# A change to a kernel

A Trainium2 kernel in Tile. Each change is traced through the code before it is run; then its result is given, and at the end why.

## The inputs

From the reference program:

~~~python
D_MODEL = 1024
BATCH = 1
SEQ = 1024
DEPTH = 2
N_META = 16
CHUNK = 64
N_PAD = (-N_META) % CHUNK
DN_HEADS = 4
DN_HEAD_DIM = 128
DN_WIDTH = DN_HEADS * DN_HEAD_DIM
SC_GROUPS = 4
SC_WIDTH = D_MODEL - DN_WIDTH
MIX_WIDTH = DN_WIDTH + SC_WIDTH
DN_CONV = 3
SC_CONV = 3
D_FF = ((-(-8 * D_MODEL // 3) + 255) // 256) * 256
RMS_EPS = 1e-6
L2_EPS = 1e-6
IN_SIZES = (3 * DN_WIDTH, DN_WIDTH, 2 * DN_HEADS, 2 * DN_HEADS, SC_WIDTH, SC_WIDTH, SC_WIDTH)
IN_WIDTH = 4 * DN_WIDTH + 4 * DN_HEADS + 3 * SC_WIDTH
kernel_name = "hymba_gdn_shortconv_encoder"
_drawn_inputs = setup_inputs
def setup_inputs(seed: int = 0) -> dict:
    key = jax.random.key(seed)
    ks = jax.random.split(key, 16)
    f32 = jnp.float32
    x = jax.random.normal(ks[0], (BATCH, SEQ, D_MODEL), f32)
    meta_tokens = jax.random.normal(ks[1], (N_META, D_MODEL), f32)
    norm1_w = 1.0 + 0.01 * jax.random.normal(ks[2], (DEPTH, D_MODEL), f32)
    w_in = jax.random.normal(ks[3], (DEPTH, D_MODEL, IN_WIDTH), f32) * D_MODEL ** -0.5
    conv_qkv_w = jax.random.normal(ks[4], (DEPTH, DN_CONV, 3 * DN_WIDTH), f32) * DN_CONV ** -0.5
    a_log = jnp.log(jax.random.uniform(ks[5], (DEPTH, 2, DN_HEADS), f32, minval=1.0, maxval=16.0))
    dt = jnp.exp(jax.random.uniform(ks[6], (DEPTH, 2, DN_HEADS), f32,
                                    minval=math.log(1e-3), maxval=math.log(1e-1)))
    dt_bias = dt + jnp.log(-jnp.expm1(-dt))
    dn_norm_w = 1.0 + 0.01 * jax.random.normal(ks[7], (DEPTH, DN_HEAD_DIM), f32)
    sc_conv_w = jax.random.normal(ks[8], (DEPTH, SC_CONV, SC_WIDTH), f32) * SC_CONV ** -0.5
    w_out = jax.random.normal(ks[9], (DEPTH, MIX_WIDTH, D_MODEL), f32) * MIX_WIDTH ** -0.5
    norm2_w = 1.0 + 0.01 * jax.random.normal(ks[10], (DEPTH, D_MODEL), f32)
    w_gate_up = jax.random.normal(ks[11], (DEPTH, D_MODEL, 2 * D_FF), f32) * D_MODEL ** -0.5
    w_down = jax.random.normal(ks[12], (DEPTH, D_FF, D_MODEL), f32) * D_FF ** -0.5
    final_norm_w = 1.0 + 0.01 * jax.random.normal(ks[13], (D_MODEL,), f32)
    return {"x": x, "meta_tokens": meta_tokens, "norm1_w": norm1_w, "w_in": w_in,
            "conv_qkv_w": conv_qkv_w, "a_log": a_log, "dt_bias": dt_bias,
            "dn_norm_w": dn_norm_w, "sc_conv_w": sc_conv_w, "w_out": w_out,
            "norm2_w": norm2_w, "w_gate_up": w_gate_up, "w_down": w_down,
            "final_norm_w": final_norm_w}
def setup_inputs(seed=0):
    import zlib
    import numpy as np
    out = dict(_drawn_inputs(seed))
    spreads = {}
    factors = {'meta_tokens': 2.865,
     'norm1_w': 3.116,
     'dn_norm_w': 8.0,
     'norm2_w': 6.153,
     'final_norm_w': 5.486}
    for name, (base, spread) in spreads.items():
        noise = np.random.default_rng([zlib.crc32(name.encode()), seed]).standard_normal(out[name].shape)
        drawn = base * np.exp(spread * noise) if base else spread * noise
        out[name] = __import__('jax').numpy.asarray(drawn.astype(out[name].dtype))
    for name, factor in factors.items():
        out[name] = (out[name] * factor).astype(out[name].dtype)
    return out
~~~

## The kernel

This version passes the check below. Parts that the changes do not touch are left out, as marked.

~~~python
from contextlib import ExitStack
import concourse.bass as bass
import concourse.tile as tile
from concourse import mybir
from concourse._compat import with_exitstack
F32 = mybir.dt.float32
F32R = mybir.dt.float32r
BF16 = mybir.dt.bfloat16
AF = mybir.ActivationFunctionType
ALU = mybir.AluOpType
DEPTH = 2
D = 1024
KT = 8
NMETA = 16
L = 1040
H = 4
HD = 128
FT = 22
EPS = 1e-6
NEG = -1e30
C_ID, C_UT, C_LT, C_NF, C_NB, C_SEL, C_SEL2, C_MISC = 0, 128, 256, 384, 512, 640, 704, 720
C_W = 724
P_L = 65
P_N1, P_N2, P_CV, P_SC, P_DN = 0, 8, 16, 52, 64
P_W = 2 * P_L + 8
FULL = [(0, 348), (348, 694), (694, 1040)]
TAIL = [(16, 528), (528, 1040)]
FIN = [(16, 528), (528, 784), (784, 1040)]
GROUPS = [list(range(0, 6)), list(range(6, 12)), list(range(12, 17)), list(range(17, 22))]
@with_exitstack
def trunk(ctx: ExitStack, tc: tile.TileContext, xT, w_in, w_ba, w_out, w_gu, w_dn,
          par_d, alog_d, dtb_d, cst_d, eye_d, out):
    nc = tc.nc
    sb = ctx.enter_context(tc.tile_pool(name="sb", bufs=1))
    wp = ctx.enter_context(tc.tile_pool(name="wp", bufs=3))
    dram = ctx.enter_context(tc.tile_pool(name="dram", bufs=1, space=bass.MemoryType.DRAM))
    psacc = ctx.enter_context(tc.tile_pool(name="psacc", bufs=3, space=bass.MemoryType.PSUM))
    psa = ctx.enter_context(tc.tile_pool(name="psa", bufs=5, space=bass.MemoryType.PSUM))
    cnt = [0]
    def nm(p):
        cnt[0] += 1
        return f"{p}_{cnt[0]}"
    def big(tag, dt=F32):
        return sb.tile([128, 4, L], dt, tag=tag, name=nm(tag))
    def row(tag, dt=F32, bufs=1):
        return sb.tile([128, L], dt, tag=tag, bufs=bufs, name=nm(tag))
    def t2k(tag):
        return sb.tile([128, 4, 128], F32, tag="ck2", bufs=5, name=nm(tag))
    def c4k(tag="c"):
        return sb.tile([128, L], F32, tag="c", bufs=2, name=nm(tag))
    def pa(p=128):
        return psa.tile([128, 512], F32, tag="a", name=nm("pa"))
    def pacc():
        return psacc.tile([128, 512], F32, tag="acc", name=nm("acc"))
    def at_prio(p):
        tc.cur_priority = p
    mm = nc.tensor.matmul
    act = nc.scalar.activation
    tt = nc.vector.tensor_tensor
    stt = nc.vector.scalar_tensor_tensor
    ts = nc.vector.tensor_scalar
    ptt = nc.gpsimd.tensor_tensor
    dma = nc.sync.dma_start
    ident = sb.tile([128, 128], F32, name="ident")
    utri = sb.tile([128, 128], F32, name="utri")
    ltri = sb.tile([128, 128], F32, name="ltri")
    sel = sb.tile([128, 8, 8], F32, name="sel")
    sel2 = sb.tile([32, 16], F32, name="sel2")
    misc = sb.tile([128, 4], F32, name="misc")
    par = sb.tile([128, P_W], F32, name="par")
# ... lines 71 to 78 left out
    ones = sb.tile([128, 128], F32, name="ones")
    nc.vector.memset(ones, 1.0)
    epsc = sb.tile([128, 1], F32, name="epsc")
    nc.vector.memset(epsc, EPS)
    onec = sb.tile([128, 1], F32, name="onec")
    nc.vector.memset(onec, 1.0)
    identb = sb.tile([128, 128], BF16, name="identb")
    negm = [sb.tile([128, 128], BF16, name="negf"), sb.tile([128, 128], BF16, name="negb")]
    ctmp = c4k()
    dma(ctmp[:, 0:256], cst_d[:, C_NF:C_NF + 256])
    nc.vector.tensor_copy(identb, ident)
    nc.vector.tensor_copy(negm[0], ctmp[:, 0:128])
    nc.vector.tensor_copy(negm[1], ctmp[:, 128:256])
    alog = sb.tile([128, 2, 8], F32, name="alog")
    dtb = sb.tile([128, 2, 8], F32, name="dtb")
    dma(alog, alog_d.partition_broadcast(128))
    dma(dtb, dtb_d.partition_broadcast(128))
    def wload(src, nk, m=128):
        res = []
        for k0 in range(0, nk, 4):
            kk = min(4, nk - k0)
            raw = wp.tile([128, 4, 128], F32, tag="raw", bufs=2, name=nm("raw"))
            hi = wp.tile([128, 4, 128], F32R, tag="whi", name=nm("whi"))
            lo = wp.tile([128, 4, 128], F32R, tag="wlo", name=nm("wlo"))
            dma(raw[:, 0:kk, :], src[:, k0:k0 + kk, :])
            act(out=hi[:, 0:kk, :], in_=raw[:, 0:kk, :], func=AF.Copy)
            ptt(out=lo[:, 0:kk, :], in0=raw[:, 0:kk, :], in1=hi[:, 0:kk, :].bitcast(F32), op=ALU.subtract)
            for k in range(kk):
                res.append((hi[:, k, :], lo[:, k, :]))
        return res
    def dense(ws, xs, chunks, evac, pool=None):
        for (n0, n1) in chunks:
            n = n1 - n0
            ps = (pool or pacc)()
            K = len(xs)
            for k in range(K):
                (wh, wl), (xh, xl) = ws[k], xs[k]
                mm(ps[:, :n], wh, xh[:, n0:n1], start=(k == 0), stop=False)
                mm(ps[:, :n], wh, xl[:, n0:n1], start=False, stop=False)
                mm(ps[:, :n], wl, xh[:, n0:n1], start=False, stop=(k == K - 1))
            evac(ps[:, :n], n0, n1)
    def split_scaled(h, wcol, xh, xl):
        act(out=xh, in_=h, func=AF.Copy, scale=wcol)
        stt(out=xl, in0=h, scalar=wcol, in1=xh.bitcast(F32), op0=ALU.mult, op1=ALU.subtract)
    def add_sq(h, ss, first):
        if first:
            act(out=ss, in_=h, func=AF.Square)
        else:
            sq = c4k("sq")[:, 0:h.shape[1]]
            act(out=sq, in_=h, func=AF.Square)
            tt(out=ss, in0=ss, in1=sq, op=ALU.add)
    def finish_rstd(ss, chunks):
        for (n0, n1) in chunks:
            n = n1 - n0
            ps = pa()
            mm(ps[:, :n], ones, ss[:, n0:n1], start=True, stop=True)
            act(out=ss[:, n0:n1], in_=ps[:, :n], func=AF.Sqrt, scale=1.0 / D, bias=epsc)
            nc.vector.reciprocal(out=ss[:, n0:n1], in_=ss[:, n0:n1])
    S = [(("a0", "a1", "a2"), "a3"), (("b0", "b1", "b2"), "b3")]
    def new_x(tags):
        (t0, t1, t2), r = tags
        A, B, C = big(t0, F32R), big(t1, F32R), big(t2, F32R)
        R = [row(r, F32R, 4) for _ in range(4)]
        return [(A[:, k, :], B[:, k, :]) for k in range(4)] + [(C[:, k, :], R[k]) for k in range(4)]
    x = new_x(S[0])
    h0 = [big(S[1][0][0]), big(S[1][0][1])]
    ss = row("rstd")
    hv = [h0[m // 4][:, m % 4, :] for m in range(KT)]
    pre = {i: wload(w_in[0, i], KT) for i in range(1)}
    for m in range(KT):
        dma(hv[m], xT[m])
        split_scaled(hv[m], par[:, P_N1 + m:P_N1 + m + 1], *x[m])
    for m in range(KT):
        add_sq(hv[m], ss, m == 0)
    finish_rstd(ss, FULL)
    hsrc = xT
    for l in range(DEPTH):
        last = l == DEPTH - 1
        X, Y = S[l % 2], S[1 - l % 2]
        pcol = lambda c: par[:, l * P_L + c:l * P_L + c + 1]
        rstd = ss
        base = tc.cur_priority
        def inproj(i, evac, pool=None):
            ws = pre.pop(i) if i in pre else wload(w_in[l, i], KT)
            dense(ws, x, FULL, evac, pool)
        def to_row(t):
            def f(ps, n0, n1):
                tt(out=t[:, n0:n1], in0=ps, in1=rstd[:, n0:n1], op=ALU.mult)
            return f
        def trow():
            return row(Y[1], F32, 4)
        def conv(src, dst, wc):
            act(out=dst, in_=src, func=AF.Copy, scale=pcol(wc + 1))
            stt(out=dst[:, 1:L], in0=src[:, 0:L - 1], scalar=pcol(wc), in1=dst[:, 1:L], op0=ALU.mult, op1=ALU.add)
            stt(out=dst[:, 0:L - 1], in0=src[:, 1:L], scalar=pcol(wc + 2), in1=dst[:, 0:L - 1], op0=ALU.mult, op1=ALU.add)
        szd = dram.tile([4, 128, L], F32, name=nm("szd"))
        yd = dram.tile([4, 128, L], F32, name=nm("yd"))
        vkd = dram.tile([9, 128, 2, 512], F32, name=nm("vkd"))
        aqd = dram.tile([9, 2, 128, 2, 512], F32, name=nm("aqd"))
        rnd = dram.tile([8, L], F32, name=nm("rnd"))
        od = dram.tile([9, 128, 512], F32, name=nm("od"))
        hd = dram.tile([KT, 128, L], F32, name=nm("hd"))
        m0d = dram.tile([2, 2, 4, 16, 16], F32, name=nm("m0d"))
        kq = {"q": big(Y[0][1]), "k": big(Y[0][0])}
        QT, KTt = kq["q"], kq["k"]
        l2 = [pa() for _ in FULL]
        for i in range(8):
            t = trow()
            inproj(i, to_row(t), pa if l == 0 and i == 1 else None)
            dst = (QT if i < 4 else KTt)[:, i % 4, :]
            conv(t, dst, P_CV + 3 * i)
            act(out=dst, in_=dst, func=AF.Silu)
            sq = c4k("sq")
            act(out=sq, in_=dst, func=AF.Square)
            for j, (n0, n1) in enumerate(FULL):
                mm(l2[j][0:8, :n1 - n0], sel[:, i, :], sq[:, n0:n1], start=(i == 0), stop=(i == 7), skip_group_check=True)
        r8 = c4k("r8")[0:8]
        for j, (n0, n1) in enumerate(FULL):
            act(out=r8[:, n0:n1], in_=l2[j][0:8, :n1 - n0], func=AF.Sqrt, scale=l2scale, bias=l2bias)
        nc.vector.reciprocal(out=r8, in_=r8)
        dma(rnd, r8)
        for i in range(4):
            t = trow()
            inproj(8 + i, to_row(t))
            v = trow()
# ... lines 204 to 226 left out
        wr = wp.tile([128, 4, 128], F32, tag="raw", bufs=2, name=nm("war"))[:, 0, :].rearrange("p (k m) -> p k m", k=8)
        wb = wp.tile([128, 4, 128], F32R, tag="whi", name=nm("wba"))[:, 0:2, :].rearrange("p a (b m) -> p (a b) m", m=32)
        dma(wr, w_ba[l])
        act(out=wb[:, :, 0:16], in_=wr, func=AF.Copy)
        tt(out=wb[:, :, 16:32], in0=wr, in1=wb[:, :, 0:16].bitcast(F32), op=ALU.subtract)
        bat = c4k("bat")
        for (n0, n1) in FULL:
# ... lines 234 to 242 left out
        def small(n):
            return sb.tile([128, 2, 9, 4], F32, tag=n, name=nm(n))
        def fl(t):
            return t.rearrange("p a b c -> p (a b c)")
# ... lines 247 to 261 left out
        tt(out=sv[1], in0=sv[1], in1=sv[2], op=ALU.mult)
        tt(out=sv[2], in0=sv[1], in1=sv[1], op=ALU.mult)
# ... lines 264 to 283 left out
        tt(out=fl(bkd), in0=psG[:, 72:144], in1=fl(negG), op=ALU.add)
        act(out=fl(bkd), in_=fl(bkd), func=AF.Exp)
        tt(out=fl(bkd), in0=fl(bkd), in1=fl(beta), op=ALU.mult)
# ... lines 287 to 308 left out
        Pd = [sb.tile([128, 4 * L], F32, tag=f"P{d}", name=nm("P")) for d in range(2)]
        Pv = [p[:, 0:4096].rearrange("p (q i) -> p q i", i=128) for p in Pd]
        at0 = [sb.tile([16, 4, 16], F32, tag=f"at0{d}", name=nm("at0")) for d in range(2)]
        P0 = [sb.tile([16, 4, 16], F32, tag=f"P0{d}", name=nm("P0")) for d in range(2)]
        qd0 = sb.tile([128, 4, 16], F32, tag="qd0", name=nm("qd0"))
        dirs0 = [0] if last else [0, 1]
        mts = sb.tile([128, 4 * L], F32, tag=Y[0][2], name=nm("mt"))[0:4, 0:1536].rearrange("p (d w a b) -> p d w a b", d=2, w=3, a=16)
        for c in range(9):
            n = 16 if c == 0 else 128
            s0 = 0 if c == 0 else 16 + 128 * (c - 1)
            ps = pa()
            for h in range(H):
                nc.tensor.transpose(ps[0:n, h * 128:(h + 1) * 128], KTt[:, h, s0:s0 + n], ident)
            kt = t2k("kt")
            act(out=kt[0:n].rearrange("p a b -> p (a b)"), in_=ps[0:n], func=AF.Copy)
            dma(vkd[c, 0:n, 1, :], kt[0:n].rearrange("p a b -> p (a b)"))
            kqp = [pa(), pa()]
            for h in range(H):
                o = (h % 2) * 256
                mm(kqp[h // 2][0:n, o:o + n], KTt[:, h, s0:s0 + n], KTt[:, h, s0:s0 + n], start=True, stop=True)
                mm(kqp[h // 2][0:n, o + 128:o + 128 + n], KTt[:, h, s0:s0 + n], QT[:, h, s0:s0 + n], start=True, stop=True)
            for d in (dirs0 if c == 0 else (0, 1)):
                tri = (utri, ltri)[d]
                gr = pa().rearrange("p (h i) -> p h i", h=4)
                for h in range(H):
                    mm(gr[:, h, 0:n], g[0:n, d, c, h:h + 1].to_broadcast([n, 128]), tri[0:n, 0:n], start=(h == 0), stop=True, skip_group_check=True)
                aq = c4k("aq")
                at = aq[:, 0:512].rearrange("p (h i) -> p h i", h=4)
                qd = aq[:, 512:1024].rearrange("p (h i) -> p h i", h=4)
                if c > 0 or d == 1:
                    eg = t2k("eg")
                    act(out=eg[:, :, 0:n], in_=gr[:, :, 0:n], func=AF.Exp)
                    tt(out=qd0 if c == 0 else qd, in0=QT[:, :, s0:s0 + n], in1=eg[:, :, 0:n], op=ALU.mult)
                mm(gr[0:n, :, 0:n], identb[0:n, 0:n], negm[d][0:n, 0:n].unsqueeze(1).to_broadcast([n, 4, n]), start=False, stop=True, skip_group_check=True)
                dt_ = t2k("dt")
                for h in range(H):
                    act(out=dt_[0:n, h, 0:n], in_=gr[0:n, h, 0:n], func=AF.Exp, bias=negG[0:n, d, c, h:h + 1])
                for j in range(2):
                    qk = kqp[j].rearrange("p (a b i) -> p a b i", a=2, b=2)[0:n, :, 1, 0:n]
# ... lines 348 to 355 left out
                else:
                    Wm, Zm, Tm = (mts[:, d, w] for w in range(3))
                    dma(m0d[d, 0].rearrange("h j i -> j h i"), P0[d])
                    dma(Wm, m0d[d, 0])
                    dma(Zm, eye_d[0:4, :, :][:, 0:16, 0:16])
                    for s in (range(15, 0, -1) if d == 0 else range(0, 15)):
                        r0, r1, a0, a1 = (0, s, s, 16) if d == 0 else (s + 1, 16, 0, s + 1)
                        sh = [4, r1 - r0, a1 - a0]
                        ptt(out=Tm[:, r0:r1, a0:a1], in0=Wm[:, r0:r1, s:s + 1].to_broadcast(sh), in1=Zm[:, s:s + 1, a0:a1].to_broadcast(sh), op=ALU.mult)
                        ptt(out=Zm[:, r0:r1, a0:a1], in0=Zm[:, r0:r1, a0:a1], in1=Tm[:, r0:r1, a0:a1], op=ALU.subtract)
                    dma(m0d[d, 1], Zm)
                    dma(P0[d], m0d[d, 1].rearrange("h j i -> j h i"))
        Z0 = P0
        for d in range(2):
            tmp = big(Y[0][2])
            W = tmp[:, 0, 0:1024].rearrange("p (a b) -> p a b", a=32)
            Tm = tmp[:, 1, 0:1024].rearrange("p (a b) -> p a b", a=32)
            Xi = tmp[:, 2, 0:1024].rearrange("p (a b) -> p a b", a=32)
            XB = tmp[:, 3, 0:1024].rearrange("p (q c) -> p q c", q=32)
            P_ = Pv[d]
            B = [slice(32 * b, 32 * b + 32) for b in range(4)]
            dma(Xi, eye_d)
            for b in range(4):
                nc.vector.transpose(out=W[B[b]], in_=P_[B[b], :, B[b]].rearrange("p q i -> p i q"))
            for j in (range(0, 31) if d == 0 else range(31, 0, -1)):
                i0, i1, a0, a1 = (j + 1, 32, 0, j + 1) if d == 0 else (0, j, j, 32)
                sh = [128, i1 - i0, a1 - a0]
                tt(out=Tm[:, i0:i1, a0:a1], in0=W[:, i0:i1, j:j + 1].to_broadcast(sh), in1=Xi[:, j:j + 1, a0:a1].to_broadcast(sh), op=ALU.mult)
                tt(out=Xi[:, i0:i1, a0:a1], in0=Xi[:, i0:i1, a0:a1], in1=Tm[:, i0:i1, a0:a1], op=ALU.subtract)
            for b in range(4):
                nc.vector.transpose(out=P_[B[b], :, B[b]].rearrange("p q i -> p i q"), in_=Xi[B[b]])
                nc.vector.transpose(out=XB[B[b]].rearrange("p q c -> p c q"), in_=Xi[B[b]].rearrange("p i c -> p c i"))
            pairs = [(0, 1), (2, 3)] if d == 0 else [(3, 2), (1, 0)]
            QS = tmp[:, 2, 0:1024].rearrange("p (q c) -> p q c", q=32)
            X64 = tmp[:, 0:2, :].rearrange("p a b -> p (a b)")[:, 0:2048].rearrange("p (q c) -> p q c", q=32)
            for pi, (f, s) in enumerate(pairs):
                for qh in range(2):
                    qs = slice(16 * qh, 16 * qh + 16)
                    ps = pa().rearrange("p (q c) -> p q c", c=32)
                    for q in range(16):
                        mm(ps[B[s], q, :], P_[B[f], 16 * qh + q, B[s]], XB[B[f], 16 * qh + q, :], start=True, stop=True)
                    act(out=QS[B[s], qs, :], in_=ps[B[s]], func=AF.Copy, scale=-1.0)
                    ps = pa().rearrange("p (q c) -> p q c", c=32)
                    for q in range(16):
                        mm(ps[B[f], q, :], QS[B[s], 16 * qh + q, :], P_[B[s], 16 * qh + q, B[s]], start=True, stop=True)
# ... lines 401 to 410 left out
            F_, S_ = (slice(0, 64), slice(64, 128)) if d == 0 else (slice(64, 128), slice(0, 64))
            for qh in range(4):
                qs = slice(8 * qh, 8 * qh + 8)
                ps = pa().rearrange("p (q c) -> p q c", c=64)
                for q in range(8):
                    mm(ps[S_, q, :], P_[F_, 8 * qh + q, S_], X64[F_, 8 * qh + q, :], start=True, stop=True)
                act(out=X64[S_, qs, :], in_=ps[S_], func=AF.Copy, scale=-1.0)
                ps = pa().rearrange("p (q c) -> p q c", c=64)
                for q in range(8):
                    mm(ps[F_, q, :], X64[S_, 8 * qh + q, :], P_[S_, 8 * qh + q, S_], start=True, stop=True)
                act(out=P_[F_, qs, S_], in_=ps[F_], func=AF.Copy)
        O = big(Y[0][2])
        rec = sb.tile([128, 4 * L], F32, tag=Y[0][1], name=nm("rec"))
        St = [t2k("S") for _ in range(2)]
        done = set()
        def v4(t, p=128):
            return t[0:p].rearrange("p (h e) -> p h e", h=4)
        def scan_step(d, c, first, final):
            n = 16 if c == 0 else 128
            s0 = 0 if c == 0 else 16 + 128 * (c - 1)
            base = d * 2048
            V, K, A, Qd = (rec[:, base + 512 * i:base + 512 * i + 512].rearrange("p (h e) -> p h e", h=4) for i in range(4))
            dma(V[0:n].rearrange("p h e -> p (h e)"), vkd[c, 0:n, 0, :])
            if not final:
# ... lines 435 to 443 left out
                Zs = [Z0[d][:, h, :] for h in range(4)]
                As = [at0[d][:, h, :] for h in range(4)]
                Qs = [qd0[:, h, :] for h in range(4)]
            if first:
                r = V
            else:
                ks = v4(pa())
                for h in range(H):
                    mm(ks[0:n, h, :], KTt[:, h, s0:s0 + n], St[d][:, h, :], start=True, stop=True)
                r = t2k("r")
                for h in range(H):
                    stt(out=r[0:n, h, :], in0=ks[0:n, h, :], scalar=negE[0:n, d, c, h:h + 1], in1=V[0:n, h, :], op0=ALU.mult, op1=ALU.add)
            vr = v4(pa())
            for h in range(H):
                mm(vr[0:n, h, :], Zs[h], r[0:n, h, :], start=True, stop=True)
            vv = c4k("vv")
            vn, vs = v4(vv[:, 0:512]), v4(vv[:, 512:1024])
            need_o = not (c == 0 and d == 0)
            for h in range(H):
                if not final:
                    act(out=vs[0:n, h, :], in_=vr[0:n, h, :], func=AF.Copy, scale=bkd[0:n, d, c, h:h + 1])
            if need_o:
                for h in range(H):
                    act(out=vn[0:n, h, :], in_=vr[0:n, h, :], func=AF.Copy, scale=beta[0:n, d, c, h:h + 1])
            if not final:
                su = v4(pa())
                for h in range(H):
                    mm(su[:, h, :], K[0:n, h, :], vs[0:n, h, :], start=True, stop=True)
            extra = None
            if c == 0 and d == 1:
                vr2 = v4(pa())
                for h in range(H):
                    mm(vr2[0:n, h, :], Z0[0][:, h, :], V[0:n, h, :], start=True, stop=True)
                extra = v4(vv[:, 512:1024])
                for h in range(H):
                    act(out=extra[0:n, h, :], in_=vr2[0:n, h, :], func=AF.Copy, scale=beta[0:n, 0, 0, h:h + 1])
            if need_o:
                po = v4(pa())
                for h in range(H):
                    if not first:
                        mm(po[0:n, h, :], Qs[h], St[d][:, h, :], start=True, stop=False, skip_group_check=True)
                    mm(po[0:n, h, :], As[h], vn[0:n, h, :], start=first, stop=extra is None, skip_group_check=True)
                    if extra is not None:
                        mm(po[0:n, h, :], at0[0][:, h, :], extra[0:n, h, :], start=False, stop=True, skip_group_check=True)
            if not final:
                for h in range(H):
                    if first:
                        nc.vector.tensor_copy(St[d][:, h, :], su[:, h, :])
                    else:
                        stt(out=St[d][:, h, :], in0=St[d][:, h, :], scalar=gl[:, d, c, h:h + 1], in1=su[:, h, :], op0=ALU.mult, op1=ALU.add)
            if need_o:
                pof = po[0:n].rearrange("p h e -> p (h e)")
                if c > 0 and c not in done:
                    done.add(c)
                    o = t2k("o")
                    act(out=o.rearrange("p h e -> p (h e)"), in_=pof, func=AF.Copy)
                    dma(od[c], o.rearrange("p h e -> p (h e)"))
                else:
                    finalize(c, n, s0, po, pof)
        def finalize(c, n, s0, po, pof):
            tb = trow()
            o = tb[0:n, 0:512].rearrange("p (h e) -> p h e", h=4)
            sz = tb[:, 512:1024].rearrange("p (h e) -> p h e", h=4)[:, :, 0:n]
            dma(sz, szd[:, :, s0:s0 + n].rearrange("m p t -> p m t"))
            if c > 0:
                dma(tb[0:n, 0:512], od[c])
                tt(out=tb[0:n, 0:512], in0=pof, in1=tb[0:n, 0:512], op=ALU.add)
            else:
                nc.vector.tensor_copy(tb[0:n, 0:512], pof)
            st = sb.tile([128, 4], F32, tag="st", bufs=2, name=nm("st"))
            for h in range(H):
                act(out=po[0:n, h, :], in_=o[:, h, :], func=AF.Square, accum_out=st[0:n, h:h + 1])
            act(out=st[0:n], in_=st[0:n], func=AF.Sqrt, scale=1.0 / HD, bias=epsc[0:n])
            nc.vector.reciprocal(out=st[0:n], in_=st[0:n])
            tt(out=o, in0=o, in1=st[0:n].unsqueeze(2).to_broadcast([n, 4, 128]), op=ALU.mult)
            pt = v4(pa())
            for h in range(H):
                nc.tensor.transpose(pt[:, h, 0:n], o[:, h, :], ident[0:n, 0:n])
            tt(out=O[:, :, s0:s0 + n], in0=pt[:, :, 0:n], in1=sz, op=ALU.mult)
        for s in range(9):
            scan_step(0, s, s == 0, s == 8)
            if s < 8 or not last:
                scan_step(1, 8 - s, s == 0, s == (7 if last else 8))
        main = tc.cur_priority
        at_prio(base + 2000000)
        chunks = TAIL if last else FULL
        hb = [big(X[0][0]), big(X[0][1])]
        hr = [hb[m // 4][:, m % 4, :] for m in range(KT)]
        t0 = 16 if last else 0
        yh = big(X[0][2], F32R)
        ys = []
        for i in range(4):
            t = trow()
            dma(t, yd[i])
            yl = row(X[1], F32R, 4)
            act(out=yh[:, i, :], in_=t, func=AF.Copy)
            ptt(out=yl, in0=t, in1=yh[:, i, :].bitcast(F32), op=ALU.subtract)
            ys.append((yh[:, i, :], yl))
        def add_h(m):
            def f(ps, n0, n1):
                tt(out=hr[m][:, n0:n1], in0=ps, in1=hr[m][:, n0:n1], op=ALU.add)
            return f
        for m in range(KT):
            dma(hr[m][:, t0:L], hsrc[m][:, t0:L])
            dense(wload(w_out[l, m, :, 4:8, :], 4), ys, chunks, add_h(m))
        at_prio(main)
        oh, ol = (sb.tile([128, 4, L], F32R, tag=f"P{d}", name=nm("o")) for d in range(2))
        for (n0, n1) in chunks[1:] + chunks[:1]:
            for h in range(H):
                act(out=oh[:, h, n0:n1], in_=O[:, h, n0:n1], func=AF.Copy)
                tt(out=ol[:, h, n0:n1], in0=O[:, h, n0:n1], in1=oh[:, h, n0:n1].bitcast(F32), op=ALU.subtract)
        os_ = [(oh[:, h, :], ol[:, h, :]) for h in range(H)]
        at_prio(base + 3000000)
        x2 = new_x(Y)
        ss = row("rstd")
        for m in range(KT):
            dense(wload(w_out[l, m, :, 0:4, :], 4), os_, chunks, add_h(m))
            cut = lambda t: t[:, t0:L]
            split_scaled(cut(hr[m]), pcol(P_N2 + m), cut(x2[m][0]), cut(x2[m][1]))
            add_sq(cut(hr[m]), cut(ss), m == 0)
        finish_rstd(ss, chunks)
        rstd2 = ss
        ah, al = (sb.tile([128, 4, L], F32R, tag=f"P{d}", name=nm("a")) for d in range(2))
        ax = big(X[0][2], F32R)
        slots = [(ah[:, i, :], al[:, i, :]) for i in range(4)] + [(ax[:, i, :], ax[:, 2 + i, :]) for i in range(2)]
        def frow():
            return row(X[1], F32, 4)
        for gi, grp in enumerate(GROUPS):
            for fi, f in enumerate(grp):
                t = frow()
                def ev_g(ps, n0, n1):
                    tt(out=t[:, n0:n1], in0=ps, in1=rstd2[:, n0:n1], op=ALU.mult)
                dense(wload(w_gu[l, f, 0], KT), x2, chunks, ev_g)
                act(out=t[:, t0:L], in_=t[:, t0:L], func=AF.Silu)
                ptt(out=t[:, t0:L], in0=t[:, t0:L], in1=rstd2[:, t0:L], op=ALU.mult)
                u = frow()
                def ev_u(ps, n0, n1):
                    tt(out=u[:, n0:n1], in0=ps, in1=t[:, n0:n1], op=ALU.mult)
                    a_h, a_l = slots[fi]
                    act(out=a_h[:, n0:n1], in_=u[:, n0:n1], func=AF.Copy)
                    tt(out=a_l[:, n0:n1], in0=u[:, n0:n1], in1=a_h[:, n0:n1].bitcast(F32), op=ALU.subtract)
                dense(wload(w_gu[l, f, 1], KT), x2, chunks, ev_u)
            lastg = gi == len(GROUPS) - 1
            if lastg:
                ss = row("rstd")
                if not last:
                    x = new_x(Y)
            wd = lambda m: wload(w_dn[l, m, :, grp[0]:grp[-1] + 1, :], len(grp))
            sl = slots[:len(grp)]
            if not (last and lastg):
                for m in range(KT):
                    dense(wd(m), sl, chunks, add_h(m))
                    if lastg:
                        split_scaled(hr[m], par[:, (l + 1) * P_L + P_N1 + m:(l + 1) * P_L + P_N1 + m + 1], *x[m])
                        dma(hd[m], hr[m])
                        add_sq(hr[m], ss, m == 0)
            else:
                for (n0, n1) in FIN:
                    for m in range(KT):
                        dense(wd(m), sl, [(n0, n1)], add_h(m))
                        add_sq(hr[m][:, n0:n1], ss[:, n0:n1], m == 0)
                        act(out=hr[m][:, n0:n1], in_=hr[m][:, n0:n1], func=AF.Copy, scale=par[:, 2 * P_L + m:2 * P_L + m + 1])
                    finish_rstd(ss, [(n0, n1)])
                    for m in range(KT):
                        (tt if m % 2 == 0 else ptt)(out=hr[m][:, n0:n1], in0=hr[m][:, n0:n1], in1=ss[:, n0:n1], op=ALU.mult)
                        dma(out[m][:, n0 - 16:n1 - 16], hr[m][:, n0:n1])
        if not last:
            finish_rstd(ss, FULL)
        hsrc = hd
_NAMES = ["xT", "w_in", "w_ba", "w_out", "w_gu", "w_dn", "par", "alog", "dtb", "cst", "eye"]
def layout(**inp):
    import numpy as np
    f = lambda n: np.asarray(inp[n], dtype=None)
    a = {}
    h = np.concatenate([f("meta_tokens"), f("x")[0]], axis=0)
    a["xT"] = np.ascontiguousarray(h.T).reshape(8, 128, L)
    def tiles(w, kt):
        d, k, m = w.shape
        return np.ascontiguousarray(w.reshape(d, kt, 128, m // 128, 128).transpose(0, 3, 2, 1, 4))
# ... lines 623 to 629 left out
    a["w_out"] = tiles(f("w_out"), 8)
    gu = tiles(f("w_gate_up"), 8)
    a["w_gu"] = np.ascontiguousarray(gu.reshape(DEPTH, 2, FT, 128, 8, 128).transpose(0, 2, 1, 3, 4, 5))
    a["w_dn"] = tiles(f("w_down"), FT)
# ... lines 634 to 663 left out
def kernel(**inputs):
# ... lines 665 to 670 left out
    for name in _NAMES:
        arrays[f"in_{name}"] = lay[name]
        args.append(nc.dram_tensor(f"in_{name}", lay[name].shape, mybir.dt.from_np(lay[name].dtype), kind="ExternalInput").ap())
    args.append(nc.dram_tensor("out_0", (8, 128, 1024), F32, kind="ExternalOutput").ap())
# ... lines 675 to 680 left out
~~~

## The check

Each version is built for the chip and then run in the instruction-level simulator with its race detector on. The run must end, and the outputs must be finite and agree with the reference within bounds. A version can fail by a data race, a semaphore race, a deadlock, NaN or inf, wrong values, a read of memory that it has not written, or a refusal by the build. The simulator fills memory that was never written with NaN and refuses most reads of bytes that still belong to an earlier tile. Tile gives a tile its slot at its first write; tiles of one tag take their slots in the order in which the code first writes them, while other ready work may be reordered; a deadlock over slots is found when the kernel is built.

## Change 1, to the kernel above

~~~diff
--- before.py
+++ after.py
@@ -34,8 +34,7 @@
     sb = ctx.enter_context(tc.tile_pool(name="sb", bufs=1))
     wp = ctx.enter_context(tc.tile_pool(name="wp", bufs=3))
     dram = ctx.enter_context(tc.tile_pool(name="dram", bufs=1, space=bass.MemoryType.DRAM))
-    psacc = ctx.enter_context(tc.tile_pool(name="psacc", bufs=3, space=bass.MemoryType.PSUM))
-    psa = ctx.enter_context(tc.tile_pool(name="psa", bufs=5, space=bass.MemoryType.PSUM))
+    psp = ctx.enter_context(tc.tile_pool(name="psp", bufs=2, space=bass.MemoryType.PSUM))
     cnt = [0]
     def nm(p):
         cnt[0] += 1
@@ -48,10 +47,19 @@
         return sb.tile([128, 4, 128], F32, tag="ck2", bufs=5, name=nm(tag))
     def c4k(tag="c"):
         return sb.tile([128, L], F32, tag="c", bufs=2, name=nm(tag))
-    def pa(p=128):
-        return psa.tile([128, 512], F32, tag="a", name=nm("pa"))
+    def bank(tag):
+        return psp.tile([128, 512], F32, tag=tag, name=nm("p" + tag))
+    def pa():
+        return bank("a")
+    turn = [0]
     def pacc():
-        return psacc.tile([128, 512], F32, tag="acc", name=nm("acc"))
+        return bank("acc")
+    def pwide():
+        turn[0] += 1
+        return bank(("acc", "f")[turn[0] % 2])
+    def pfirst():
+        turn[0] += 1
+        return bank(("acc", "a")[turn[0] % 2])
     def at_prio(p):
         tc.cur_priority = p
     mm = nc.tensor.matmul
@@ -93,16 +101,19 @@
     dtb = sb.tile([128, 2, 8], F32, name="dtb")
     dma(alog, alog_d.partition_broadcast(128))
     dma(dtb, dtb_d.partition_broadcast(128))
-    def wload(src, nk, m=128):
+    def wsplit(src, hi, lo):
+        kk = src.shape[1]
+        raw = wp.tile([128, 4, 128], F32, tag="raw", bufs=2, name=nm("raw"))
+        dma(raw[:, 0:kk, :], src)
+        act(out=hi, in_=raw[:, 0:kk, :], func=AF.Copy)
+        ptt(out=lo, in0=raw[:, 0:kk, :], in1=hi.bitcast(F32), op=ALU.subtract)
+    def wload(src, nk):
         res = []
         for k0 in range(0, nk, 4):
             kk = min(4, nk - k0)
-            raw = wp.tile([128, 4, 128], F32, tag="raw", bufs=2, name=nm("raw"))
             hi = wp.tile([128, 4, 128], F32R, tag="whi", name=nm("whi"))
             lo = wp.tile([128, 4, 128], F32R, tag="wlo", name=nm("wlo"))
-            dma(raw[:, 0:kk, :], src[:, k0:k0 + kk, :])
-            act(out=hi[:, 0:kk, :], in_=raw[:, 0:kk, :], func=AF.Copy)
-            ptt(out=lo[:, 0:kk, :], in0=raw[:, 0:kk, :], in1=hi[:, 0:kk, :].bitcast(F32), op=ALU.subtract)
+            wsplit(src[:, k0:k0 + kk, :], hi[:, 0:kk, :], lo[:, 0:kk, :])
             for k in range(kk):
                 res.append((hi[:, k, :], lo[:, k, :]))
         return res
@@ -138,7 +149,7 @@
     def new_x(tags):
         (t0, t1, t2), r = tags
         A, B, C = big(t0, F32R), big(t1, F32R), big(t2, F32R)
-        R = [row(r, F32R, 4) for _ in range(4)]
+        R = [row(r, F32R, 3) for _ in range(3)] + [row(r + "f", F32R)]
         return [(A[:, k, :], B[:, k, :]) for k in range(4)] + [(C[:, k, :], R[k]) for k in range(4)]
     x = new_x(S[0])
     h0 = [big(S[1][0][0]), big(S[1][0][1])]
@@ -166,7 +177,7 @@
                 tt(out=t[:, n0:n1], in0=ps, in1=rstd[:, n0:n1], op=ALU.mult)
             return f
         def trow():
-            return row(Y[1], F32, 4)
+            return row(Y[1], F32, 3)
         def conv(src, dst, wc):
             act(out=dst, in_=src, func=AF.Copy, scale=pcol(wc + 1))
             stt(out=dst[:, 1:L], in0=src[:, 0:L - 1], scalar=pcol(wc), in1=dst[:, 1:L], op0=ALU.mult, op1=ALU.add)
@@ -181,10 +192,10 @@
         m0d = dram.tile([2, 2, 4, 16, 16], F32, name=nm("m0d"))
         kq = {"q": big(Y[0][1]), "k": big(Y[0][0])}
         QT, KTt = kq["q"], kq["k"]
-        l2 = [pa() for _ in FULL]
+        l2 = [bank("f"), bank("f"), bank("b")]
         for i in range(8):
             t = trow()
-            inproj(i, to_row(t), pa if l == 0 and i == 1 else None)
+            inproj(i, to_row(t), pfirst if l == 0 and i < 2 else None)
             dst = (QT if i < 4 else KTt)[:, i % 4, :]
             conv(t, dst, P_CV + 3 * i)
             act(out=dst, in_=dst, func=AF.Silu)
@@ -322,14 +333,14 @@
             kt = t2k("kt")
             act(out=kt[0:n].rearrange("p a b -> p (a b)"), in_=ps[0:n], func=AF.Copy)
             dma(vkd[c, 0:n, 1, :], kt[0:n].rearrange("p a b -> p (a b)"))
-            kqp = [pa(), pa()]
+            kqp = [bank("f"), bank("f")]
             for h in range(H):
                 o = (h % 2) * 256
                 mm(kqp[h // 2][0:n, o:o + n], KTt[:, h, s0:s0 + n], KTt[:, h, s0:s0 + n], start=True, stop=True)
                 mm(kqp[h // 2][0:n, o + 128:o + 128 + n], KTt[:, h, s0:s0 + n], QT[:, h, s0:s0 + n], start=True, stop=True)
             for d in (dirs0 if c == 0 else (0, 1)):
                 tri = (utri, ltri)[d]
-                gr = pa().rearrange("p (h i) -> p h i", h=4)
+                gr = bank("b").rearrange("p (h i) -> p h i", h=4)
                 for h in range(H):
                     mm(gr[:, h, 0:n], g[0:n, d, c, h:h + 1].to_broadcast([n, 128]), tri[0:n, 0:n], start=(h == 0), stop=True, skip_group_check=True)
                 aq = c4k("aq")
@@ -366,8 +377,12 @@
                     dma(m0d[d, 1], Zm)
                     dma(P0[d], m0d[d, 1].rearrange("h j i -> j h i"))
         Z0 = P0
+        top = tc.cur_priority
         for d in range(2):
-            tmp = big(Y[0][2])
+            if d == 1:
+                at_prio(top + 100000)
+            itt = (tt, ptt)[d]
+            tmp = big(Y[0][2 - d])
             W = tmp[:, 0, 0:1024].rearrange("p (a b) -> p a b", a=32)
             Tm = tmp[:, 1, 0:1024].rearrange("p (a b) -> p a b", a=32)
             Xi = tmp[:, 2, 0:1024].rearrange("p (a b) -> p a b", a=32)
@@ -380,8 +395,8 @@
             for j in (range(0, 31) if d == 0 else range(31, 0, -1)):
                 i0, i1, a0, a1 = (j + 1, 32, 0, j + 1) if d == 0 else (0, j, j, 32)
                 sh = [128, i1 - i0, a1 - a0]
-                tt(out=Tm[:, i0:i1, a0:a1], in0=W[:, i0:i1, j:j + 1].to_broadcast(sh), in1=Xi[:, j:j + 1, a0:a1].to_broadcast(sh), op=ALU.mult)
-                tt(out=Xi[:, i0:i1, a0:a1], in0=Xi[:, i0:i1, a0:a1], in1=Tm[:, i0:i1, a0:a1], op=ALU.subtract)
+                itt(out=Tm[:, i0:i1, a0:a1], in0=W[:, i0:i1, j:j + 1].to_broadcast(sh), in1=Xi[:, j:j + 1, a0:a1].to_broadcast(sh), op=ALU.mult)
+                itt(out=Xi[:, i0:i1, a0:a1], in0=Xi[:, i0:i1, a0:a1], in1=Tm[:, i0:i1, a0:a1], op=ALU.subtract)
             for b in range(4):
                 nc.vector.transpose(out=P_[B[b], :, B[b]].rearrange("p q i -> p i q"), in_=Xi[B[b]])
                 nc.vector.transpose(out=XB[B[b]].rearrange("p q c -> p c q"), in_=Xi[B[b]].rearrange("p i c -> p c i"))
@@ -419,9 +434,14 @@
                 for q in range(8):
                     mm(ps[F_, q, :], X64[S_, 8 * qh + q, :], P_[S_, 8 * qh + q, S_], start=True, stop=True)
                 act(out=P_[F_, qs, S_], in_=ps[F_], func=AF.Copy)
-        O = big(Y[0][2])
-        rec = sb.tile([128, 4 * L], F32, tag=Y[0][1], name=nm("rec"))
+        at_prio(top + 50000)
+        rec = sb.tile([128, 4 * L], F32, tag=Y[0][2], name=nm("rec"))
+        O = big(Y[0][1])
         St = [t2k("S") for _ in range(2)]
+        vvs = [c4k("vv") for _ in range(2)]
+        bk = [[bank("f"), bank("f")], [bank("b"), bank("b")]]
+        fin = row(Y[1] + "f")
+        nfin = [0]
         done = set()
         def v4(t, p=128):
             return t[0:p].rearrange("p (h e) -> p h e", h=4)
@@ -444,20 +464,21 @@
                 Zs = [Z0[d][:, h, :] for h in range(4)]
                 As = [at0[d][:, h, :] for h in range(4)]
                 Qs = [qd0[:, h, :] for h in range(4)]
+            b0, b1 = (v4(t) for t in bk[d])
+            vv = vvs[d]
+            vn, vs = v4(vv[:, 0:512]), v4(vv[:, 512:1024])
             if first:
                 r = V
             else:
-                ks = v4(pa())
+                ks = b0
                 for h in range(H):
                     mm(ks[0:n, h, :], KTt[:, h, s0:s0 + n], St[d][:, h, :], start=True, stop=True)
-                r = t2k("r")
+                r = vn
                 for h in range(H):
                     stt(out=r[0:n, h, :], in0=ks[0:n, h, :], scalar=negE[0:n, d, c, h:h + 1], in1=V[0:n, h, :], op0=ALU.mult, op1=ALU.add)
-            vr = v4(pa())
+            vr = b1
             for h in range(H):
                 mm(vr[0:n, h, :], Zs[h], r[0:n, h, :], start=True, stop=True)
-            vv = c4k("vv")
-            vn, vs = v4(vv[:, 0:512]), v4(vv[:, 512:1024])
             need_o = not (c == 0 and d == 0)
             for h in range(H):
                 if not final:
@@ -466,19 +487,19 @@
                 for h in range(H):
                     act(out=vn[0:n, h, :], in_=vr[0:n, h, :], func=AF.Copy, scale=beta[0:n, d, c, h:h + 1])
             if not final:
-                su = v4(pa())
+                su = b0
                 for h in range(H):
                     mm(su[:, h, :], K[0:n, h, :], vs[0:n, h, :], start=True, stop=True)
             extra = None
             if c == 0 and d == 1:
-                vr2 = v4(pa())
+                vr2 = b0
                 for h in range(H):
                     mm(vr2[0:n, h, :], Z0[0][:, h, :], V[0:n, h, :], start=True, stop=True)
                 extra = v4(vv[:, 512:1024])
                 for h in range(H):
                     act(out=extra[0:n, h, :], in_=vr2[0:n, h, :], func=AF.Copy, scale=beta[0:n, 0, 0, h:h + 1])
             if need_o:
-                po = v4(pa())
+                po = b1
                 for h in range(H):
                     if not first:
                         mm(po[0:n, h, :], Qs[h], St[d][:, h, :], start=True, stop=False, skip_group_check=True)
@@ -501,25 +522,26 @@
                 else:
                     finalize(c, n, s0, po, pof)
         def finalize(c, n, s0, po, pof):
-            tb = trow()
-            o = tb[0:n, 0:512].rearrange("p (h e) -> p h e", h=4)
-            sz = tb[:, 512:1024].rearrange("p (h e) -> p h e", h=4)[:, :, 0:n]
+            ob = fin[:, 512 * (nfin[0] % 2):512 * (nfin[0] % 2) + 512]
+            nfin[0] += 1
+            o = ob[0:n].rearrange("p (h e) -> p h e", h=4)
+            sz = O[:, :, s0:s0 + n]
             dma(sz, szd[:, :, s0:s0 + n].rearrange("m p t -> p m t"))
             if c > 0:
-                dma(tb[0:n, 0:512], od[c])
-                tt(out=tb[0:n, 0:512], in0=pof, in1=tb[0:n, 0:512], op=ALU.add)
+                dma(ob[0:n], od[c])
+                tt(out=ob[0:n], in0=pof, in1=ob[0:n], op=ALU.add)
             else:
-                nc.vector.tensor_copy(tb[0:n, 0:512], pof)
+                nc.vector.tensor_copy(ob[0:n], pof)
+            pt = v4(pa())
             st = sb.tile([128, 4], F32, tag="st", bufs=2, name=nm("st"))
             for h in range(H):
-                act(out=po[0:n, h, :], in_=o[:, h, :], func=AF.Square, accum_out=st[0:n, h:h + 1])
+                act(out=pt[0:n, h, :], in_=o[:, h, :], func=AF.Square, accum_out=st[0:n, h:h + 1])
             act(out=st[0:n], in_=st[0:n], func=AF.Sqrt, scale=1.0 / HD, bias=epsc[0:n])
             nc.vector.reciprocal(out=st[0:n], in_=st[0:n])
             tt(out=o, in0=o, in1=st[0:n].unsqueeze(2).to_broadcast([n, 4, 128]), op=ALU.mult)
-            pt = v4(pa())
             for h in range(H):
                 nc.tensor.transpose(pt[:, h, 0:n], o[:, h, :], ident[0:n, 0:n])
-            tt(out=O[:, :, s0:s0 + n], in0=pt[:, :, 0:n], in1=sz, op=ALU.mult)
+            tt(out=sz, in0=pt[:, :, 0:n], in1=sz, op=ALU.mult)
         for s in range(9):
             scan_step(0, s, s == 0, s == 8)
             if s < 8 or not last:
@@ -535,7 +557,7 @@
         for i in range(4):
             t = trow()
             dma(t, yd[i])
-            yl = row(X[1], F32R, 4)
+            yl = row(X[1], F32R, 3) if i < 3 else row(X[1] + "f", F32R)
             act(out=yh[:, i, :], in_=t, func=AF.Copy)
             ptt(out=yl, in0=t, in1=yh[:, i, :].bitcast(F32), op=ALU.subtract)
             ys.append((yh[:, i, :], yl))
@@ -557,7 +579,7 @@
         x2 = new_x(Y)
         ss = row("rstd")
         for m in range(KT):
-            dense(wload(w_out[l, m, :, 0:4, :], 4), os_, chunks, add_h(m))
+            dense(wload(w_out[l, m, :, 0:4, :], 4), os_, chunks, add_h(m), pwide)
             cut = lambda t: t[:, t0:L]
             split_scaled(cut(hr[m]), pcol(P_N2 + m), cut(x2[m][0]), cut(x2[m][1]))
             add_sq(cut(hr[m]), cut(ss), m == 0)
@@ -567,13 +589,13 @@
         ax = big(X[0][2], F32R)
         slots = [(ah[:, i, :], al[:, i, :]) for i in range(4)] + [(ax[:, i, :], ax[:, 2 + i, :]) for i in range(2)]
         def frow():
-            return row(X[1], F32, 4)
+            return row(X[1], F32, 3)
         for gi, grp in enumerate(GROUPS):
             for fi, f in enumerate(grp):
                 t = frow()
                 def ev_g(ps, n0, n1):
                     tt(out=t[:, n0:n1], in0=ps, in1=rstd2[:, n0:n1], op=ALU.mult)
-                dense(wload(w_gu[l, f, 0], KT), x2, chunks, ev_g)
+                dense(wload(w_gu[l, f, 0], KT), x2, chunks, ev_g, pwide)
                 act(out=t[:, t0:L], in_=t[:, t0:L], func=AF.Silu)
                 ptt(out=t[:, t0:L], in0=t[:, t0:L], in1=rstd2[:, t0:L], op=ALU.mult)
                 u = frow()
@@ -582,7 +604,7 @@
                     a_h, a_l = slots[fi]
                     act(out=a_h[:, n0:n1], in_=u[:, n0:n1], func=AF.Copy)
                     tt(out=a_l[:, n0:n1], in0=u[:, n0:n1], in1=a_h[:, n0:n1].bitcast(F32), op=ALU.subtract)
-                dense(wload(w_gu[l, f, 1], KT), x2, chunks, ev_u)
+                dense(wload(w_gu[l, f, 1], KT), x2, chunks, ev_u, pwide)
             lastg = gi == len(GROUPS) - 1
             if lastg:
                 ss = row("rstd")
@@ -592,15 +614,27 @@
             sl = slots[:len(grp)]
             if not (last and lastg):
                 for m in range(KT):
-                    dense(wd(m), sl, chunks, add_h(m))
+                    dense(wd(m), sl, chunks, add_h(m), pwide)
                     if lastg:
                         split_scaled(hr[m], par[:, (l + 1) * P_L + P_N1 + m:(l + 1) * P_L + P_N1 + m + 1], *x[m])
                         dma(hd[m], hr[m])
                         add_sq(hr[m], ss, m == 0)
             else:
+                kk = len(grp)
+                wr = [big(Y[0][i], F32R).rearrange("p a b -> p (a b)")[:, 0:4096].rearrange("p (k m) -> p k m", m=128) for i in range(3)]
+                wds = []
+                for m in range(KT):
+                    o_ = (m if m < 6 else m - 6) * kk
+                    hi = wr[0 if m < 6 else 2][:, o_:o_ + kk]
+                    o_ += 0 if m < 6 else 2 * kk
+                    lo = wr[1 if m < 6 else 2][:, o_:o_ + kk]
+                    for k0 in range(0, kk, 4):
+                        k1 = min(k0 + 4, kk)
+                        wsplit(w_dn[l, m, :, grp[0] + k0:grp[0] + k1, :], hi[:, k0:k1], lo[:, k0:k1])
+                    wds.append([(hi[:, k], lo[:, k]) for k in range(kk)])
                 for (n0, n1) in FIN:
                     for m in range(KT):
-                        dense(wd(m), sl, [(n0, n1)], add_h(m))
+                        dense(wds[m], sl, [(n0, n1)], add_h(m), pwide)
                         add_sq(hr[m][:, n0:n1], ss[:, n0:n1], m == 0)
                         act(out=hr[m][:, n0:n1], in_=hr[m][:, n0:n1], func=AF.Copy, scale=par[:, 2 * P_L + m:2 * P_L + m + 1])
                     finish_rstd(ss, [(n0, n1)])
~~~

### Trace

1. The hunks in order.
 - Pools: `psacc` (3) and `psa` (5) become `psp`, bufs=2, with tags `a`, `acc`, `f`, `b`; `pwide` and `pfirst` alternate tags.
 - `wsplit` is factored out of `wload`.
 - Rows: tags `a3`/`b3` go from 4 slots to 3, plus `a3f`/`b3f` with one slot each, in `new_x`, `trow`, the `yl` rows, `frow`.
 - `l2` takes f,f,b; in-projections 0 and 1 of layer 0 use `pfirst`; `kqp` takes f,f; `gr` takes b.
 - Inversion: `d == 1` moves to `Y[0][1]`, GpSimd arithmetic and a later priority.
 - Scan: `rec` moves to `Y[0][2]`, `O` to `Y[0][1]`; `vvs`, `bk` and `fin` live for the whole scan; r shares `vn`; ks/su/vr2 share `b0`, vr/po share `b1`.
 - `finalize`: `ob` halves of `fin`, `sz` inside `O`, squares written to `pt`.
 - Feed-forward: `pwide`; the final down weights are kept in the `Y` bigs.

2. PSUM space. Four tags times 2 slots of [128,512] F32 is 8 banks of 2 KiB, exactly the 8 per partition that the Trainium skill's PSUM page gives. It fits with nothing spare.

3. Do long-held banks starve anyone? `l2` holds f,f,b over i=0..7. Projections use acc/a for layer 0, i<2, then acc. In layer 1 they all use acc. None needs f or b before `l2` is read into `r8`. In the chunk loop, each c takes one a, two f, and one b per direction; a direction's `qk` reads `kqp`, and the next c waits for those reads. In the scan, `bk` holds f,f,b,b. The only new PSUM tile there is `pt` on a. The `w_out` 4:8 products take acc. `pwide` first asks for f in the `w_out` 0:4 products, which read `oh`, so the scan must be over anyway. No cycle.

4. Row counts. `new_x` makes three `a3` rows plus one `a3f`: four in all, so the bytes are unchanged. `frow` holds t and u: 2 of 3. `yl` takes three plus the `f` row. `finalize` no longer calls `trow`. Layer 0: `fin` holds `b3f`, then `x2`'s R[3] takes it after the last finalize, then the next `x`'s R[3] takes it once gate/up has finished reading `x2`. That follows code order. Lines 204 to 226 are left out, so their count of simultaneous `trow` and `pa` tiles cannot be formed; the same holds for `pa` in lines 234 to 308.

5. Is anything live in `Y[0][1]` when `tmp` for d=1 is first written? `QT` sits there. Its last reads are `kqp` and the `qd` products, all in the chunk loop. The scan reads `KTt` from `Y[0][0]`, `qd0` from its own tag and `Qd` from `rec`. So `QT` can be released. Tag sequences are b2: mts, tmp0, rec; b1: QT, tmp1, O. `O` waits for the d=1 inversion, which waits for nothing in the scan, so the scan's lower priority number cannot close a cycle. At its first use `scan_step(1, 8, ...)` reads `Pd[1]`, an ordinary tracked dependency.

6. GpSimd operands. `itt` is `ptt` for d=1; W, Tm and Xi are views of `tmp`, in SBUF. First trip j=31: rows 0:31, columns 31:32; middle j=16: rows 0:16, columns 16:32; last j=1: row 0:1, columns 1:32. Row j is read while only rows below j are written. No operand is in PSUM, and each partition reads only itself, so the consecutive-Pool-instruction warning about cores reading another core's partitions does not bite.

7. Scan step with shared tiles, s=0, d=0, c=0, n=16. `r = V`; vr goes to b1, vs is scaled, su goes to b0, and St[0] is copied from b0. No output is needed. Middle s=4, d=0, c=4: ks in b0; `stt` writes r into vn; vr in b1 reads r; the acts write vs and then vn, after those matmuls; su overwrites b0, whose ks readers precede it; po overwrites b1, whose vr readers precede it; St is updated from b0 after po has read St. Each overwrite follows its readers in code, so Tile orders it.

8. Could an old `has_written` bit add vr into po? The Trainium skill's PSUM page says a starting matmul clears the bank's bits over its quadrants and overwrites. Each head opens po with `start=True` on Qs, or on As when `first`, and closes its accumulation before the next head starts. With c=0, d=1 the `extra` product finishes a head before the next begins. Clearing bits does not clear data. Values hold.

9. Does `extra` collide with vs, or vr2 with su? Both need c=0 and d=1. That is s=8 of a non-last layer, where `final` is true, so neither vs nor su is made. In the last layer s=8 is skipped for d=1. Closed by `if s < 8 or not last`.

10. Slots of `c`: `vvs` takes both until the scan ends. The steps and finalize ask for no other `c4k` in the printed lines, nor do `add_h` products; `add_sq` comes after the scan. Part of `scan_step` is left out. `ck2` holds St×2 and o: 3 of 5.

11. `finalize`. `ob` is columns 0:512 or 512:1024 of 1040. `sz` loads `O[:, :, s0:s0 + n]` and is read and overwritten in place by one `tt`, at equal elements. Squares fill `pt[0:n]`, are never read, and the transposes then write `pt[:, h, 0:n]`, the exact region read, also for n=16. In the last layer O columns 0:16 are unwritten, but TAIL begins at 16. The deferred read of po's bank is gone; `pof` is read once by the add or copy.

12. Final weights. kk=5. m=0..5 use slots 0:30 of 32 in `wr[0]` and `wr[1]`. m=6: hi 0:5, lo 10:15; m=7: hi 5:10, lo 15:20 of `wr[2]`. No overlap. k0=0 writes 4 slots and k0=4 writes 1, so all five are written before `dense` reads them. Their tags a0,a1,a2 held `x2`, whose last reads are group 3's gate/up products, earlier in code. `hr` and `ax` use b tags, and `sl` uses P0, P1 and b2. `wsplit` takes kk from `src.shape[1]`, 4 or 1, matching its raw slice.

13. Weighing. The riskiest new access is `tmp` for d=1 over `QT`, closed because `QT`'s last reads are the `qd` product and `kqp`. Next is b0/b1 reuse, closed by reader order and `start=True`. No printed line yields a fault. What remains is slot demand for 3 `trow` rows and 2 `a` banks in left-out code, which would appear as a deadlock. The forecast is a pass.

Verdict before the run: it passes the check (chance of passing: 82 in 100).

### Result

The version passed the check.

## Why change 1 passed

A near version deadlocked:

~~~text
DeadlockException: Deadlock detected!
Tile a0_569_5262 (needed by I-5285, InstDMACopy from kernel.py::566) is waiting for a slot of tag 'a0' of pool 'sb' (bufs=1); all of that tag's slots are held by a0_2_98.
Tile a1_570_5263 (needed by I-5481, InstDMACopy from kernel.py::566) is waiting for a slot of tag 'a1' of pool 'sb' (bufs=1); all of that tag's slots are held by a1_3_99.
Tile whi_61_386 (needed by I-390, InstActivation from kernel.py::105) is waiting for a slot of tag 'whi' of pool 'wp' (bufs=3); all of that tag's slots are held by whi_47_280, whi_50_286, whi_58_380.
[cut]
~~~

From that version to this one:

~~~diff
--- before.py
+++ after.py
@@ -58,4 +58,7 @@
         turn[0] += 1
         return bank(("acc", "f")[turn[0] % 2])
+    def pfirst():
+        turn[0] += 1
+        return bank(("acc", "a")[turn[0] % 2])
     def at_prio(p):
         tc.cur_priority = p
@@ -193,5 +196,5 @@
         for i in range(8):
             t = trow()
-            inproj(i, to_row(t), pwide if l == 0 and i < 2 else None)
+            inproj(i, to_row(t), pfirst if l == 0 and i < 2 else None)
             dst = (QT if i < 4 else KTt)[:, i % 4, :]
             conv(t, dst, P_CV + 3 * i)
~~~

The tightest place is `l2 = [bank("f"), bank("f"), bank("b")]`. Both slots of `f` are taken at the first `l2` matmuls, after projection 0, and stay held until `r8` is formed after i=7. No projection in between may ask for `f`. The line that ensures this is `inproj(i, to_row(t), pfirst if l == 0 and i < 2 else None)`: `pfirst` alternates `acc` and `a`, and later projections use `acc` alone.

The near version used `pwide` there. Counting `turn` from 0, projection 0 takes f, acc, f and its two `f` tiles can be evacuated. Then `l2` takes both `f` slots. Projection 1 takes acc, f, acc, and its middle chunk needs an `f` that frees only after i=7, which itself needs projection 1. In this version the six requests are a, acc, a, then acc, a, acc.

The message's printed part names only followers: three `whi` tiles held, so the activation that writes the next `whi` tile cannot run, and `a0_2_98` and `a1_3_99`, likely the current `x`, never released. The wait on `f` is likely in the cut part. The rule comes from the section "The check": a slot is given at first write, in code order within a tag, and a cycle over slots is found at build.

On a chip. No chip run of this version is shown, and a pass in the simulator leaves that open.

The trace in hindsight. The forecast was right. Step 3 decided it: it put `l2` on f,f,b, the early projections on acc/a, and noted that none needs `f` before `l2` is read into `r8`. It did not work out what `pwide` would do there, and step 13 ranked other accesses as riskier.

Step 11 is false in "The deferred read of po's bank is gone": the removed `act(out=po[0:n, h, :], in_=o[:, h, :], ...)` wrote squares into `po`; it did not read it.

Steps 4 and 10 left demand in unprinted lines open (`trow`, `pa`, part of `scan_step`). The pass settles that these slots suffice at build.

To carry over. When PSUM tiles are regrouped into small tags, list the tiles held across a loop and check that no accumulator requested inside that loop, by any alternating helper, rotates onto a tag whose slots they fill.
